# A change to a kernel

A Trainium2 kernel in raw Bass. Each change is traced through the code before it is run; then its result is given, and at the end why.

## The inputs

From the reference program:

~~~python
D_MODEL = 1024
BATCH = 1
SEQ = 256
DEPTH = 2
GRID_W = 64
CTX_LEN = 256
N_MIXERS = 4
EPS = 1e-6
ROPE_THETA = 10000.0
Q_BLOCK = 128
FNET_GROUPS = 8
FNET_GROUP_DIM = D_MODEL // FNET_GROUPS
DIFF_HEAD_DIM = 64
DIFF_HEADS = D_MODEL // (2 * DIFF_HEAD_DIM)
HGRN_EXPAND = 128
HGRN_HEADS = D_MODEL // HGRN_EXPAND
HGRN_HEAD_V = D_MODEL // HGRN_HEADS
HGRN_FORGET_DIM = HGRN_HEADS * HGRN_EXPAND
HGRN_CHUNK = 64
GQA_HEAD_DIM = 128
GQA_Q_HEADS = D_MODEL // GQA_HEAD_DIM
GQA_KV_HEADS = 2
GQA_GROUP = GQA_Q_HEADS // GQA_KV_HEADS
D_FF = -(-8 * D_MODEL // (3 * 256)) * 256
N_FNET_LAYERS = len(range(0, DEPTH, N_MIXERS))
N_DIFF_LAYERS = len(range(1, DEPTH, N_MIXERS))
N_HGRN_LAYERS = len(range(2, DEPTH, N_MIXERS))
N_GQA_LAYERS = len(range(3, DEPTH, N_MIXERS))
DEPTH_2 = 1
N_META = 16
MLA_HEADS = 8
MLA_NOPE = 128
MLA_ROPE = 64
MLA_V = 128
MLA_Q_RANK = 256
MLA_KV_RANK = 256
MLA_WIDTH = MLA_HEADS * MLA_V
ROPE_BASE = 10000.0
NA_HEADS = 16
NA_HEAD_DIM = 64
def setup_inputs(seed=0):
    out = dict(first_inputs(seed))
    for name, value in second_inputs(seed + 1).items():
        if name != "x":
            out[name + "_2"] = value
    return out
def setup_inputs(seed=0):
    import zlib
    import numpy as np
    out = dict(_drawn_inputs(seed))
    spreads = {}
    factors = {'fnet_b_out': 7.473,
     'diff_q_gain': 8.0,
     'diff_k_gain': 8.0,
     'diff_lambda': 2.975,
     'diff_subln_gain': 5.308,
     'norm_w_2': 5.962,
     'q_lat_norm_w_2': 8.0,
     'kv_lat_norm_w_2': 8.0,
     'mla_qn_w_2': 8.0,
     'mla_qpe_w_2': 8.0,
     'mla_kn_w_2': 8.0,
     'mla_kpe_w_2': 8.0,
     'na_q_norm_w_2': 8.0,
     'na_k_norm_w_2': 8.0,
     'na_meta_bias_2': 3.872}
    for name, (base, spread) in spreads.items():
        noise = np.random.default_rng([zlib.crc32(name.encode()), seed]).standard_normal(out[name].shape)
        drawn = base * np.exp(spread * noise) if base else spread * noise
        out[name] = jnp.asarray(drawn.astype(out[name].dtype))
    for name, factor in factors.items():
        out[name] = (out[name] * factor).astype(out[name].dtype)
    return out
~~~

## The kernel

This version passes the check below. Parts that the changes do not touch are left out, as marked.

~~~python
import math
from contextlib import ExitStack
import numpy as np
import concourse.bass as bass
from concourse import mybir
F32 = mybir.dt.float32
F32R = mybir.dt.float32r
ACT = mybir.ActivationFunctionType
ALU = mybir.AluOpType
AX_X = mybir.AxisListType.X
P = 128
D = 1024
KD = D // P
L = 256
# ... lines 15 to 24 left out
N_META = 16
# ... lines 26 to 30 left out
RAW_SLOTS = 4
SPLIT_SLOTS = 4
AHEAD = SPLIT_SLOTS
SLAB = 2048
# ... lines 35 to 43 left out
KEYS = (NEAR + N_META, 2 * N_META + NEAR)
KEYS_AT = (0, NEAR)
# ... lines 46 to 101 left out
    at, out = 0, {}
# ... lines 103 to 107 left out
G = slab_starts()
DQ_G = [G["diff_qv"] + 2 * s for s in range(4)]
DV_G = [G["diff_qv"] + 2 * s + 1 for s in range(4)]
NAV_G = [G["mix"] + 2 * s for s in range(3)] + [G["nav3"]]
# ... lines 112 to 122 left out
    _group.update(first=len(ADA_SLABS), pairs_before=sum(x["n"] for x in ADA_GROUPS[:_g]))
# ... lines 124 to 132 left out
def build(nc, d, out):
    with ExitStack() as ctx:
        def sb(name, shape, dt=F32):
            return ctx.enter_context(nc.sbuf_tensor(name, shape, dt))
        def sem(name):
            return ctx.enter_context(nc.semaphore(name))
        ps = ctx.enter_context(nc.psum_tensor("ps", [P, 8, 512], F32))
        x_lat = sb("x_lat", [P, KD, L])
        x_ctx = sb("x_ctx", [P, KD, LC])
        x_meta = sb("x_meta", [P, KD, N_META])
        HW = L2 + L
# ... lines 144 to 147 left out
        raw = sb("raw", [P, RAW_SLOTS, SLAB])
# ... lines 149 to 155 left out
        nrm = sb("nrm", [P, 2, HW])
        t1 = sb("t1", [P, L2])
# ... lines 158 to 181 left out
        T, at = {}, 0
# ... lines 183 to 185 left out
        def view(at, n, pattern=None, **kw):
# ... lines 187 to 233 left out
        x_ctx_flat = x_ctx[:].rearrange("p k n -> p (k n)")
# ... lines 235 to 237 left out
        wTs = x_ctx_flat[:, 2 * L:4 * L].rearrange("p (c n) -> p c n", c=2)
        wT2 = x_ctx_flat[:, 0:4 * L].rearrange("p (c j n) -> p c j n", c=2, j=2)
        wTm = x_ctx_flat[0:32 + N_META, 4 * L:5 * L]
        def nv_side(rows, at, n):
            if at < 512:
                return tab[rows, ROTARY_AT + at:ROTARY_AT + at + n]
            return x_ctx_flat[rows, 6 * L + at - 512:6 * L + at - 512 + n]
        def nv_of(t, at, n):
            if t < 2:
                return nv_real[:, t, at:at + n]
            return nv_side(slice(0, N_META), at, n)
# ... lines 249 to 255 left out
        def par_of(name, k=0, n=1):
            at = N_ADA + PAR_AT[name] + k
            return par[:, at:at + n]
# ... lines 259 to 272 left out
        landed = [sem(f"slab_landed_{i}") for i in range(RAW_SLOTS)]
# ... lines 274 to 290 left out
        v_ch = sem("dve_chain")
# ... lines 292 to 312 left out
        s_unit = sem("unit_done")
        s_usq = sem("unit_squared")
        s_usum = sem("unit_summed")
# ... lines 316 to 321 stand in the diff
        s_ex = sem("exp_done")
        s_lam = sem("lambda_applied")
# ... lines 324 to 349 left out
        def positive(eng, s, value):
            if type(value) is int and value <= 0:
                return
            eng.wait_ge(s, value)
        def raw_half(at):
            g, half = divmod(at, 2)
            v = raw[:, g % RAW_SLOTS, :]
# ... lines 357 to 377 left out
        def split_half(which, at):
            _, n, k = raw_half(at)
            v = which[:, at % SPLIT_SLOTS, 0:n]
            return v.rearrange("p (k n) -> p k n", k=k) if k > 1 else v
        def round_half(act, q, at):
            act.wait_ge(landed[at // 2 % RAW_SLOTS], 2 * (q - at) + 16 * (at // 2 // RAW_SLOTS + 1))
            positive(act, used, q - SPLIT_SLOTS + 1)
# ... lines 385 to 387 left out
        def split_low(dve, q, at):
            dve.wait_ge(rounded, q + 1)
            for v, place in half_parts(at):
                ins = nc.vector.tensor_tensor(place(wl), v, place(wh).bitcast(F32), ALU.subtract)
# ... lines 392 to 397 stand in the diff
            return which[:, at % SPLIT_SLOTS, 0:k * n].rearrange("p (k n) -> p k n", k=k)
        def product(o, w_hi, w_lo, m_hi, m_lo, first, last, **kw):
# ... lines 400 to 410 left out
        def mod_parts(layer, n, ctx_too):
            sec = 0 if n == 0 else 3
            parts = [(lambda k: x_lat[:, k, :], 0, L, lambda k: gsc[:, layer, n, k, 0:1],
                      lambda k: ada[:, layer, sec * KD + k, 0:1])]
            if ctx_too:
# ... lines 416 to 427 stand in the diff
                    ah, al),
        }
        BASE, SPLIT_BASE, at = {}, {}, 0
        at_s = 0
        for name, (tiles, *_rest) in NORMS.items():
            BASE[name], SPLIT_BASE[name] = at, at_s
            at += tiles
            at_s += tiles if _rest[2] is not None else 0
        ORDER = list(NORMS)
        SUMS = {"ffn0": [(5, 0, NT)], "diff": [(0, 0, NT)], "ffn1": [(7, 0, L)],
# ... lines 438 to 443 left out
        def norm_square(act, name, k):
            _, _, parts, _, _ = NORMS[name]
# ... lines 446 to 450 left out
            elif k >= 2:
                act.wait_ge(s_sum, b + k - 1)
            at = 0
            for src, _, w, _, _ in parts:
                ins = nc.scalar.activation(sq[:, k % 2, at:at + w], src(k), ACT.Square)
                at += w
            ins.then_inc(s_sq, 1)
        def norm_rstd(act, link, name):
            tiles, dim, parts, _, _ = NORMS[name]
            n = sum(p[2] for p in parts)
            act.wait_ge(s_sum, BASE[name] + tiles)
            for bank, a, b in SUMS[name]:
                ins = nc.scalar.activation(rstd[:, 1, a:b], ps[:, bank, 0:b - a], ACT.Ln, bias=eps_c[:, 0:1],
# ... lines 464 to 476 stand in the diff
        def norm_act(act, link, name):
            for k in range(NORMS[name][0]):
                norm_square(act, name, k)
            norm_rstd(act, link, name)
            if NORMS[name][3] is not None:
                norm_round(act, name)
        def norm_dve(dve, name):
            tiles, _, parts, hi, lo = NORMS[name]
            b, sb_ = BASE[name], SPLIT_BASE[name]
            dve.wait_ge(s_rstd, ORDER.index(name) + 1)
            positive(dve, s_h, b)
            def scaled(k):
                if k >= 2:
# ... lines 490 to 496 stand in the diff
                ins.then_inc(s_mul, 1)
            def shifted(k):
                dve.wait_ge(s_mul, b + k + 1)
# ... lines 500 to 507 stand in the diff
                        ins = nc.vector.scalar_tensor_tensor(
                            out=lo[:, k, off:off + w], in0=src, scalar=shift(k) if shift else 0.0,
                            in1=hi[:, k, off:off + w].bitcast(F32), op0=ALU.add, op1=ALU.subtract)
# ... lines 511 to 517 left out
        def squares_added(pool, name):
            n = sum(p[2] for p in NORMS[name][2])
            for k in range(1, N_ADDED):
                pool.wait_ge(s_sq, BASE[name] + k + 1)
                if k == 1:
                    positive(pool, s_sum, BASE[name])
# ... lines 524 to 526 left out
                nc.gpsimd.tensor_tensor(sq_acc[:, 0:n], first, sq[:, k % 2, 0:n], ALU.add).then_inc(s_added, 1)
        def norm_sum(pe, name, k):
            tiles, _, parts, _, _ = NORMS[name]
            if name in GATHERED and k < N_ADDED:
                if k == N_ADDED - 1:
                    pe.wait_ge(s_added, added_before(name, k))
                    bank, a, b = SUMS[name][0]
                    nc.tensor.matmul(ps[:, bank, 0:b - a], T["ones"], sq_acc[:, a:b], start=True, stop=False)\
# ... lines 535 to 537 left out
            for bank, a, b in SUMS[name]:
                ins = nc.tensor.matmul(ps[:, bank, 0:b - a], T["ones"], sq[:, k % 2, a:b], start=(k == 0),
# ... lines 540 to 544 left out
        def unit(kind, q, k, col, cols, width, frees, **kw):
            return dict(kind=kind, q=q, k=k, col=col, cols=cols, w=width, frees=frees, **kw)
        def seg(dst, a, b):
            return (dst, a, b)
        DIFF_UNITS, LAT_UNITS, GATE_UNITS, MLA_UNITS, NA_GATE_UNITS, NA_UNITS = [], [], [], [], [], []
        for h in range(8):
            DIFF_UNITS.append(unit("head", 2 * G["diff_k"] + h, KD, 0, P, NT, 1,
                                   red="half", dim=64, gain="dk", rope=("cos_d", "sin_d", L),
                                   out=[seg(dk[:, h, L:NT], L, NT)], dst=dk[:, h, 0:L]))
        for s in range(4):
            for h in (2 * s, 2 * s + 1):
                DIFF_UNITS.append(unit("head", 2 * DQ_G[s] + h % 2, KD, 0, P, L, 1,
                                       red="half", dim=64, gain="dq", rope=("cos_d", "sin_d", L), out=[],
                                       dst=dq[:, h, :]))
            for t in range(4):
                DIFF_UNITS.append(unit("token", 2 * DV_G[s] + 1, KD, 0, 256, P, 2 * (t == 3), tok=t * P,
                                       dst=dv[:, t, s * 256:(s + 1) * 256]))
        LAT_UNITS.append(unit("head", 2 * G["kpe"] + 1, KD, 0, P, L2, 2, red="half", dim=64,
                              gain="kpe", rope=("cos_m", "sin_m", L2), out=[],
                              dst=[(slice(0, 64), slice(0, L2), kp[0:64, :]),
                                   (slice(64, P), slice(0, L), kp[64:P, N_META:L2]),
                                   (slice(64, P), slice(L, L2), kp[64:P, 0:N_META])]))
        for m in range(2):
            LAT_UNITS.append(unit("copy", 2 * G["lat"] + m, KD, 0, P, L, 1, dst=lat32[:, m, 0:L]))
        for m in range(2):
            LAT_UNITS.append(unit("copy", 2 * G["lat"] + 2 + m, KD, 0, P, L2, 1, dst=lat32[:, m, L:HW]))
        hd = MLA_NOPE + MLA_ROPE
        def query_units(f):
            q = 2 * UQ_G[f // 2] + f % 2
            return [unit("head", q, 2, j * MLA_NOPE, P, L, 0, red="ones", dim=128, gain="qn", rope=None,
                         out=[seg(qn[:, 2 * f + j, :], 0, L)], src=0) for j in range(2)] + \
                   [unit("head", q, 2, 2 * MLA_NOPE, P, L, 1, red="half", dim=64, gain="qpe",
                         rope=("cos_m", "sin_m", L), out=[], dst=qp[:, f, :], src=0)]
        def key_value_units(h2):
            q = 2 * UKV_G[h2 // 2] + h2 % 2
            keys = [unit("head", q, 2, j * 256, P, L2, 0, red="ones", dim=128, gain="kn", rope=None,
                         out=[seg(kn[:, 2 * h2 + j, :], 0, L2)] if j == 0 else
                         [seg(kn[:, 2 * h2 + j, 0:N_META], L, L2), seg(kn[:, 2 * h2 + j, N_META:L2], 0, L)],
                         src=L) for j in range(2)]
            values = [unit("token", q, 2, None, 256, P if t < 2 else N_META, int(t == 2), tok=L + t * P, src=L,
                           dst=mv[:, t, h2 * 256:(h2 + 1) * 256] if t < 2 else
# ... lines 586 to 593 stand in the diff
            second, third = na_v[s][1:]
            ahead = [na_v[s + 1][0]] if s < 2 else []
            if s < 2:
# ... lines 597 to 604 left out
        for m in range(8):
            GATE_UNITS.append(unit("silu", 2 * G["gmla"] + m, KD, 0, P, L, 1, dst=mg[:, m, :]))
        for m in range(8):
            NA_UNITS.append(unit("head", 2 * G["naq"] + m, KD, 0, P, L, 1, red="half",
                                 dim=64, gain="naq", rope=None, out=[seg(nq[:, m, :], 0, L)]))
        for m in range(8):
            NA_UNITS.append(unit("head", 2 * G["nak"] + m, KD, 0, P, L2, 1, red="half",
# ... lines 612 to 624 stand in the diff
                n_unit += 1
                n_mid += not u["frees"]
                u["mid"] = n_mid
                if u["kind"] == "head":
                    u["h"] = n_head
                    n_head += 1
# ... lines 631 to 640 stand in the diff
            for i, u in enumerate(phase):
                u["bank"] = u.get("bank", banks[i % len(banks)])
                u["lag"] = 2 if phase is MLA_UNITS else 1
                u["prev"] = last_in.get(u["bank"])
                last_in[u["bank"]] = u
        ROPED = [u for u in ALL_UNITS if u.get("rope")]
        def unit_out(u):
            bank = u["bank"]
            if u["kind"] == "token":
                return ps[0:u["w"], bank, 0:u["cols"]]
            return ps[0:u["cols"], bank, 0:u["w"]]
        def unit_done(eng, u):
            if u["frees"]:
                eng.wait_ge(used, u["q"] + 1)
            else:
                eng.wait_ge(s_unit, u["mid"])
        def unit_start(pe, u, first_of_half):
            if first_of_half:
                pe.wait_ge(split, u["q"] + 1)
            v = u["prev"]
# ... lines 661 to 675 stand in the diff
                        return tile_of(w, q, 2, 512)[:, k, :].rearrange("p (h two e) -> p h two e", h=2,
                                                                        two=2)[:, :, 1, :]
# ... lines 678 to 682 left out
                nc.tensor.matmul(oo, mh[:, k, tok], cols(wh), start=first, stop=False)
                nc.tensor.matmul(oo, mh[:, k, tok], cols(wl), start=False, stop=False)
                ins = nc.tensor.matmul(oo, ml[:, k, tok], cols(wh), start=False, stop=last)
            elif q == 2 * G["kpe"] + 1:
                at = q - 1 + k // 4
                m = slice(off, off + u["w"])
                ins = product(o, tile_of(wh, at, 4, P)[:, k % 4, :], tile_of(wl, at, 4, P)[:, k % 4, :],
                              mh[:, k, m], ml[:, k, m], first, last)
            else:
# ... lines 692 to 694 left out
                m = slice(off, off + u["w"])
# ... lines 696 to 701 left out
        def units_pe(pe, phase, h_base=None, before=0):
            lag = phase[0]["lag"]
            for i in range(len(phase) + lag):
                if i == 0 and h_base is not None:
                    for u in phase[:2]:
                        unit_start(pe, u, True)
                    for k in range(KD):
                        pe.wait_ge(s_h, h_base + k + 1)
                        for u in phase[:2]:
                            unit_tile(u, k)
                elif before <= i < len(phase) and (i > 1 or h_base is None):
                    unit_start(pe, phase[i], i == 0 or phase[i - 1]["q"] != phase[i]["q"])
                    for k in range(phase[i]["k"]):
                        unit_tile(phase[i], k)
                if i >= lag and phase[i - lag]["kind"] == "head":
                    u = phase[i - lag]
                    h, m = u["h"], u["cols"]
                    pe.wait_ge(s_usq, h + 1)
                    positive(pe, s_urs, h - 1)
                    nc.tensor.matmul(ps[0:m, 3 + h % 2, 0:u["w"]], T[u["red"]][0:m, 0:m],
                                     sq[0:m, h % 2, 0:u["w"]], start=True, stop=True).then_inc(s_usum, 1)
        def halves_after(phase, i):
            halves = []
            if 1 <= i <= len(phase) and phase[i - 1]["frees"] == 2:
                halves.append(phase[i - 1]["q"])
            if i < len(phase) and phase[i]["frees"]:
                halves.append(phase[i]["q"] + 1 - phase[i]["frees"])
            return halves
        def units_act(act, link, phase, halves=True):
            lag = phase[0]["lag"]
            for i in range(len(phase) + lag):
                if i < len(phase):
                    u = phase[i]
                    unit_done(act, u)
                    if u["kind"] == "head":
# ... lines 737 to 743 stand in the diff
                                ins = nc.scalar.activation(place, unit_out(u)[:, c * P:(c + 1) * P], f)
                        else:
                            ins = nc.scalar.activation(u["dst"], unit_out(u), f)
                        ins.then_inc(s_ucp, 1)
                if i >= lag and phase[i - lag]["kind"] == "head":
                    u = phase[i - lag]
                    m, w = u["cols"], u["w"]
                    act.wait_ge(s_usum, u["h"] + 1)
                    positive(act, s_unrm, u["h"] - 1)
                    inverse = rstd[0:m, u["h"] % 2, 0:w]
                    link(nc.scalar.activation(inverse, ps[0:m, 3 + u["h"] % 2, 0:w], ACT.Ln,
                                              bias=eps_c[0:m, 0:1], scale=1.0 / u["dim"]))
# ... lines 756 to 761 stand in the diff
                if i >= lag and phase[i - lag]["kind"] == "head":
                    u = phase[i - lag]
                    m = u["cols"]
                    o = unit_out(u)
                    dve.wait_ge(s_urs, u["h"] + 1)
                    outs = list(u["out"])
                    if u["rope"]:
# ... lines 769 to 772 left out
                        outs.append((nrm[0:m, u["h"] % 2, 0:w], 0, w))
                    for dst, a, b in outs:
                        ins = nc.vector.scalar_tensor_tensor(
                            out=dst, in0=o[:, a:b], scalar=par_of(u["gain"])[0:m, :], in1=rstd[0:m, u["h"] % 2, a:b],
                            op0=ALU.mult, op1=ALU.mult)
                    ins.then_inc(s_unrm, 1)
                if i >= lag and phase[i - lag].get("rope"):
                    u = phase[i - lag]
# ... lines 781 to 783 left out
                    positive(dve, s_urdy, u["r"])
                    tile = nrm[0:m, u["h"] % 2, 0:w]
                    places = u["dst"] if type(u["dst"]) is list else [(slice(0, m), slice(0, w), u["dst"])]
# ... lines 787 to 789 left out
                        mark(nc.vector.tensor_tensor(turned[to], tile[at], T[sin][at, 0:w], ALU.mult))
                    link(nc.vector.tensor_tensor(t1[0:m, 0:w], tile, T[cos][0:m, 0:w], ALU.mult))
# ... lines 792 to 797 stand in the diff
            if done:
                dve.wait_ge(s_urdy, done[-1]["r"] + 1)
# ... lines 800 to 826 left out
        def att_pe(pe, a, tail, last_unit):
            for i in range(a["steps"] + 6):
# ... lines 829 to 840 left out
                if i % 2 == 1 and 0 <= (i - 5) // 2 < a["heads"]:
# ... lines 842 to 844 left out
                    if h == 0:
                        pe.wait_ge(s_ucp, 16)
                    if h % a["pair"] == 0:
                        positive(pe, s_on, a["g0"] + f - 1)
                    part = P // a["pair"]
                    row = h % a["pair"] * part
                    plan = chunk_plan(a["keys"])
                    for j, (_, n) in enumerate(plan):
                        ins = nc.tensor.matmul(o_psum(a, f)[row:row + part, :], values_of(a, h, j, n),
# ... lines 854 to 857 left out
                if 2 <= i < a["steps"] + 2:
                    j0 = i - 2
                    pe.wait_ge(s_w, a["s0"] + j0 + 1)
                    if j0 == 1:
                        pe.wait_ge(s_ucp, 16)
                    positive(pe, s_trc, a["s0"] + j0 - 1)
# ... lines 864 to 873 left out
        def att_act(act, link, a, last_unit):
            diff = a["name"] == "diff"
            for i in range(a["steps"] + 10):
# ... lines 877 to 880 left out
                if i < a["steps"]:
                    for c in range(a["maps"]):
                        act.wait_ge(s_mx, a["s0"] + i + 1)
                        src = ps[:, score_bank(a, i, c), 0:a["keys"]]
# ... lines 885 to 934 left out
        def att_dve(dve, link, mark, a, last_unit):
# ... lines 936 to 940 left out
            def weights(i, inverted):
                j = i % deep
                dve.wait_ge(v_ch, inverted)
                if diff:
# ... lines 945 to 949 left out
                    nc.vector.scalar_tensor_tensor(out=exp[:, j, 0, 0:n], in0=exp[:, j, 1, 0:n],
                                                   scalar=rc[:, j, 1:2], in1=exp[:, j, 0, 0:n],
                                                   op0=ALU.mult, op1=ALU.add).then_inc(s_w, 1)
# ... lines 953 to 1058 left out
        def mla_dve(dve, link, mark):
            for r in range(3):
                link(nc.vector.memset(exm[:, r, L2:PAIR], 0.0))
            for i in range(MLA_STEPS + 6):
# ... lines 1063 to 1074 left out
                if i % 2 == 1 and 0 <= (i - 5) // 2 < 4:
                    f = (i - 5) // 2
                    dve.wait_ge(s_pv, MLA_H0 + f + 1)
                    positive(dve, s_os, MLA_G0 + f - 1)
# ... lines 1079 to 1087 left out
        PART_AT, parts = {}, [(g, k) for g in range(4) for k in range(4)]
        for i, n in zip(range(4, 16), (1, 2, 1, 2, 1, 1, 1, 2, 1, 2, 1, 1)):
            PART_AT[i], parts = parts[:n], parts[n:]
        assert not parts
        ROUND_AT = {2: [-2], 3: [-1], 13: [0], 14: [1], 15: [2], 16: [3]}
        def latent_part(pe, g, k):
# ... lines 1094 to 1108 left out
            elif k == 3:
                ins.then_inc(s_fill, 1)
        def latent_added(dve, g):
# ... lines 1112 to 1116 left out
            nc.vector.tensor_tensor(tile, ps[:, 7, :], tile, ALU.add).then_inc(s_part, 1)
        def na_pe(pe, tail):
            pe.wait_ge(s_gap, 1)
            for i in range(NA_STEPS + 4):
                if i == 2:
                    units_pe(pe, NA_UNITS[-1:])
# ... lines 1123 to 1131 left out
                if 2 <= i < NA_STEPS + 2:
                    j0 = i - 2
# ... lines 1134 to 1140 stand in the diff
                        nc.tensor.transpose(ps[:, 4 + j0 % 2, c * P:(c + 1) * P],
                                            ex3[:, j0 % 3, c, main:main + P], T["ident"])
# ... lines 1143 to 1147 left out
                    latent_part(pe, g, k)
                if i % 2 == 0 and 0 <= (i - 4) // 2 < 8:
# ... lines 1150 to 1155 stand in the diff
                    for c in range(2):
                        nc.tensor.matmul(ps[64 * c:64 * c + 64, 6, 0:L], nv_side(slice(0, 112), head[c].start, NA_DIM),
# ... lines 1158 to 1165 left out
        def na_act(act, link):
            for i in range(NA_STEPS + 5):
                if i == 2:
                    units_act(act, link, NA_UNITS[-1:], False)
# ... lines 1170 to 1193 left out
        def na_dve(dve, link, mark):
            nc.vector.memset(wTs[0:112, :, :], 0.0).then_inc(s_sides, 1)
            dve.wait_ge(s_gap, 2)
            for i in range(NA_STEPS + 6):
# ... lines 1198 to 1200 left out
                if i < NA_STEPS:
                    f, t = divmod(i, 2)
                    n, off = KEYS[t], KEYS_AT[t]
# ... lines 1204 to 1206 left out
                    for c in range(2):
                        if t == 0:
                            dve.wait_ge(s_bias, 2 * f + c + 1)
                        nc.vector.tensor_tensor_reduce(
                            out=ex3[:, i % 3, c, 0:n], in0=ps[:, (i % 2) * 2 + c, 0:n],
                            in1=bias[:, (2 * f + c) % 4, off:off + n], scale=-1.0, scalar=3.0e38,
                            op0=ALU.add, op1=ALU.min, accum_out=nm[:, i % 3, c:c + 1]).then_inc(s_mx, 1)
                if 1 <= i <= NA_STEPS:
                    j = i - 1
                    n = KEYS[j % 2]
                    dve.wait_ge(s_ex, NA_M0 + 2 * (j + 1))
                    dve.wait_ge(v_ch, mark(nc.vector.reciprocal(rc[:, j % 3, 0:2], sm[:, j % 3, 0:2])))
# ... lines 1219 to 1224 stand in the diff
                    if f >= 2:
                        dve.wait_ge(s_os, NA_G0 + f - 1)
                    nc.vector.tensor_tensor(nrm[:, f % 2, 0:L], ps[:, 6, 0:L], ng[:, f, :],
# ... lines 1228 to 1264 left out
        def _(sp):
            def load(g, src, k, n):
                load_slab(sp, g, g, src, k, n)
            sp.dma_start(rows[0:N_PAR, P:2 * P], d["params"]).then_inc(s_rows, 16)
            sp.dma_start(tab[:, 0:FIRST], d["tables"][:, 0:FIRST]).then_inc(s_rows, 16)
            sp.dma_start(rows[0:N_ADA, 0:P], d["b_ada"]).then_inc(s_rows, 16)
            for a, src in enumerate((d["x"], d["ctx"])):
                sp.dma_start(xin[:, 2 * a:2 * a + 2, :], src[0].rearrange("(t p) n -> p t n", p=P))\
                    .then_inc(s_xin[a], 16)
            sp.dma_start(meta_in[0:N_META, :], d["meta_tokens_2"]).then_inc(s_xin[2], 16)
            sp.dma_start(big[:, TRIG_AT:TRIG_AT + FOURIER], d["fourier"]).then_inc(s_four, 16)
            def ada_load(i):
# ... lines 1277 to 1279 left out
                if before:
                    sp.wait_ge(s_adau, before[-1] + 1)
                elif slab["slot"] in ("x0", "x1"):
                    sp.wait_ge(s_f1, KD)
                elif slab["slot"] in ("ab0", "ab1", "tables"):
                    sp.wait_ge(s_f2, KD)
                elif slab["slot"] == "free":
                    sp.wait_ge(s_turn, 1)
                layer, block = divmod(group["at"] + slab["p"] * group["step"], 6 * KD)
                sp.dma_start(ada_slot(slab["slot"]),
# ... lines 1290 to 1297 left out
            for s in range(2):
                sp.wait_ge(s_adau, s + 1)
                fnet_load(s)
            ada_loads(4, 10)
            for s in (2, 3):
                sp.wait_ge(s_adau, 4 + s + 1)
# ... lines 1304 to 1331 left out
            def ffn1(i, t, at):
                for j in range(2):
                    load_slab(sp, G["ffn1_in"] + 2 * t + j, at + j,
                              d["ffn_w_in"][1, :, bass.ds(t * 256 + j * D_FF, 256)], KD, 256)
            ffn1(0, 0, G["ffn1_in"])
            with sp.Fori(0, 5) as i:
# ... lines 1338 to 1346 left out
            def na_value_load(s):
                load(NAV_G[s], w_in[0, :, IN_NAV + s * 256:IN_NAV + (s + 1) * 256], KD, 256)
# ... lines 1349 to 1361 left out
            sp.wait_ge(s_fov, 2)
# ... lines 1363 to 1365 left out
            sp.dma_start(rows_of(0, 0, D), big[:, 0:D]).then_inc(s_out, 16)
            for c in range(2):
                sp.wait_ge(s_fov, 3 + c)
                sp.dma_start(rows_of(1, c * 512, 512), big[:, D + c * 512:D + (c + 1) * 512])\
                    .then_inc(s_out, 16)
            sp.wait_ge(s_out, 48)
        @block.gpsimd
        def _(pool):
# ... lines 1374 to 1376 left out
            def late_both(i, layer, col):
                for j in range(4):
                    if type(i) is int and i == 0:
# ... lines 1380 to 1384 left out
            def late_one(i):
                for j in range(4):
                    for v in range(2):
                        buf = (2 * j + v) % 4
                        if type(i) is int and i == 0 and j < 2:
# ... lines 1390 to 1396 left out
            pool.dma_start(meta_b[:, :], bass.AP(tensor=d["meta_bias"].tensor, offset=0,
                                                 ap=[[0, P], [1, NA_HEADS * N_META]])).then_inc(s_metab, 16)
# ... lines 1399 to 1407 left out
            def side_values(at, n):
                pool.dma_start(nv_side(slice(32, 64), at, n), nv_real[96:P, 0, at:at + n]).then_inc(s_side, 16)
# ... lines 1410 to 1416 stand in the diff
            nc.gpsimd.memset(nkx[:, :, NEAR + N_META:NEAR + 2 * N_META], 0.0).then_inc(s_gap, 1)
            nc.gpsimd.memset(bias[:, :, NEAR + N_META:NEAR + 2 * N_META], MASKED).then_inc(s_gap, 1)
# ... lines 1419 to 1426 left out
            for h in range(NA_HEADS):
                s = h % 4
# ... lines 1429 to 1435 stand in the diff
                    at = RUNS_AT + (NA_HEADS - 1 - h) * RUN + REL_C * (ROWS - 1) + NEAR_C - 1 + t * SHIFT_C
                    run = bass.AP(tensor=big, offset=at, ap=[[13824, P], [-1, NEAR_C], [-REL_C, ROWS]])
                    mask = bass.AP(tensor=tab, offset=sum(list(TABLE_COLS.values())[:N_KEPT - 1]) + t * NEAR_C,
                                   ap=[[KEPT, P], [1, NEAR_C], [0, ROWS]])
                    to = t * (NEAR + 2 * N_META)
                    ins = nc.gpsimd.tensor_tensor(bias[:, s, to:to + NEAR].rearrange("p (c r) -> p c r", r=ROWS),
                                                  run, mask, ALU.add)
                ins.then_inc(s_bias, 1)
        @block.scalar
        def _(act):
            def link(ins):
                a_count[0] += 1
                ins.then_inc(a_ch, 1)
                act.wait_ge(a_ch, a_count[0])
# ... lines 1450 to 1453 left out
            link(nc.scalar.activation(cond[:, :], par_of("c", 0, 2 * KD), ACT.Silu))
# ... lines 1455 to 1470 left out
            for part in range(2):
                c = slice(part * 512, (part + 1) * 512)
# ... lines 1473 to 1496 left out
            for m, q in enumerate(FNET_OUT_Q):
# ... lines 1498 to 1500 left out
                nc.scalar.activation(ex[:, m % 2, 0, :], ps[:, m % 4, :], ACT.Identity, scale=1.0,
                                     bias=par_of("fnet_b", m)).then_inc(s_opa, 1)
# ... lines 1503 to 1509 left out
            def silu_gate(i, j, n, gtile, q):
                act.wait_ge(used, q + 1)
                positive(act, s_act, gtile + 2 * i + j - 1)
                nc.scalar.activation(nrm[:, j, 0:n], ps[:, j, 0:n], ACT.Silu).then_inc(s_silu, 1)
# ... lines 1514 to 1588 left out
            act.wait_ge(s_ucp, LAT_UNITS[-1]["c"] + 1)
# ... lines 1590 to 1605 left out
        def _(dve):
            def link(ins):
                v_count[0] += 1
                ins.then_inc(v_ch, 1)
                dve.wait_ge(v_ch, v_count[0])
# ... lines 1611 to 1634 left out
            def ada_group_out(gi):
# ... lines 1636 to 1638 left out
                nc.vector.tensor_tensor(
# ... lines 1640 to 1642 left out
                    ALU.add).then_inc(s_adav, n)
# ... lines 1644 to 1646 left out
            def late_out():
# ... lines 1648 to 1656 left out
                nc.vector.tensor_tensor(
# ... lines 1658 to 1660 left out
                    ALU.add).then_inc(s_adav, LATE_BOTH + 2 * LATE_ONE)
# ... lines 1662 to 1671 left out
            def add_halves(part):
                c = slice(part * 512, (part + 1) * 512)
                for a in range(2):
                    dve.wait_ge(s_second, 2 * part + a + 1)
# ... lines 1676 to 1678 left out
                    dve.wait_ge(s_halves, 4 * part + 2 * a + 1)
                    nc.vector.scalar_tensor_tensor(out=half_sum[a][:, c], in0=first, scalar=r, in1=half_sum[a][:, c],
                                                   op0=ALU.mult, op1=ALU.add).then_inc(s_halves, 1)
# ... lines 1682 to 1693 left out
            def inner_scaled(g):
# ... lines 1695 to 1702 left out
                nc.vector.scalar_tensor_tensor(out=first, in0=ada[:, 0, g:g + 2, :], scalar=math.sqrt(L / P),
                                               in1=first, op0=ALU.mult, op1=ALU.add).then_inc(s_f1s, 2)
            def outer_split(g):
# ... lines 1706 to 1714 left out
                nc.vector.tensor_tensor(m[:, :, L - 1:P:-1], cos[:, :, 1:P], sin, ALU.add).then_inc(s_f2d, 1)
# ... lines 1716 to 1904 left out
            for b in range(4):
# ... lines 1906 to 1911 left out
                nc.vector.tensor_tensor(big[:, b * 512:(b + 1) * 512], ps[:, b, :],
                                        x_tok[:, b // 2, b % 2 * 512:(b % 2 + 1) * 512], ALU.add).then_inc(s_fov, 1)
        @block.tensor
        def _(pe):
# ... lines 1916 to 2133 left out
            def ffn0_turn(i, at, h_base=None, between=None):
                first = i * 4 + q
                positive(pe, s_silu, i * 2)
                half_ffn(first, at, NT, 0, h_base, between)
                positive(pe, s_act, i * 2)
                half_ffn(first + 2, at + 2, NT, 2, between=(lambda: ada_turn(4)) if h_base is not None else None)
# ... lines 2140 to 2157 left out
            pe.wait_ge(s_ucp, 14)
# ... lines 2159 to 2171 left out
            def ffn1_turn(i, at, h_base=None):
                first = i * 4 + q1
                positive(pe, s_silu, i * 2 + KF)
                half_ffn(first, at, L, 0, h_base)
                positive(pe, s_act, i * 2 + KF)
# ... lines 2177 to 2196 left out
            pe.wait_ge(s_xta, 1)
            units_pe(pe, MLA_UNITS)
# ... lines 2199 to 2204 stand in the diff
                    u = NA_GATE_UNITS[i - MLA_STEPS]
                    unit_start(pe, u, True)
# ... lines 2207 to 2210 left out
            units_pe(pe, NA_UNITS[:-1])
            pe.wait_ge(s_unrm, max(u["h"] for u in NA_UNITS if u["kind"] == "head") + 1)
            pe.wait_ge(s_ucp, NA_GATE_UNITS[-1]["c"] + 1)
# ... lines 2214 to 2241 left out
def kernel(**inputs):
# ... lines 2243 to 2259 left out
    arrays = {
        "tables": kept, "fourier": fourier, "params": params, "b_ada": flat("b_ada", N_ADA, P),
        "meta_bias": flat("na_meta_bias_2", NA_HEADS * N_META),
# ... lines 2263 to 2269 left out
    d = {n[3:]: nc.dram_tensor(n, a.shape, mybir.dt.from_np(a.dtype), kind="ExternalInput").ap()
         for n, a in arrays.items()}
    out = nc.dram_tensor("out_0", (1, L, D), F32, kind="ExternalOutput").ap()
# ... lines 2273 to 2275 left out
~~~

## The check

Each version is built for the chip and then run in the instruction-level simulator with its race detector on. The run must end, and the outputs must be finite and agree with the reference within bounds. A version can fail by a data race, a semaphore race, a deadlock, NaN or inf, wrong values, a read of memory that it has not written, or a refusal by the build. The simulator fills memory that was never written with NaN and refuses most reads of bytes that still belong to an earlier tile.

## Change 1, to the kernel above

~~~diff
--- before.py
+++ after.py
@@ -316,6 +316,7 @@
         s_urs = sem("unit_rstd")
         s_unrm = sem("unit_normed")
         s_ucp = sem("unit_copied")
+        s_meta = sem("meta_values_summed")
         s_urdy = sem("unit_ready")
         s_sc = sem("scores_done")
         s_mx = sem("row_max")
@@ -392,6 +393,9 @@
             ins.then_inc(split, 1)
         def load_slab(sp, g, at, src, k, n):
             positive(sp, split, 2 * (g - RAW_SLOTS + 1))
+            for u in META_UNITS:
+                if type(g) is int and u["q"] // 2 == g - RAW_SLOTS:
+                    unit_done(sp, u)
             sp.dma_start(raw[:, at % RAW_SLOTS, 0:k * n].rearrange("p (k n) -> p k n", k=k),
                          src.rearrange("(k p) n -> p k n", p=P)).then_inc(landed[at % RAW_SLOTS], 16)
         def tile_of(which, at, k, n):
@@ -416,12 +420,14 @@
                 parts.append((lambda k: x_ctx[:, k, :], L, LC, lambda k: gsc[:, layer, n, k, 1:2],
                               lambda k: ada[:, layer, sec * KD + k, 1:2]))
             return parts
+        def meta_of(k):
+            return x_meta[:, k, :]
         NORMS = {
             "ffn0": (KD, D, mod_parts(0, 1, True), hh, hl),
             "diff": (KD, D, mod_parts(1, 0, True), hh, hl),
             "ffn1": (KD, D, mod_parts(1, 1, False), hh, hl),
             "second": (KD, D, [(lambda k: x_lat[:, k, :], 0, L, lambda k: par_of("norm_w", k), None),
-                               (lambda k: x_meta[:, k, :], L, N_META, lambda k: par_of("norm_w", k), None)],
+                               (meta_of, L, N_META, lambda k: par_of("norm_w", k), None)],
                        hh, hl),
             "lat": (2, MLA_RANK, [(lambda k: lat32[:, k, 0:L], 0, L, lambda k: par_of("q_lat", k), None),
                                   (lambda k: lat32[:, k, L:HW], L, L2, lambda k: par_of("kv_lat", k), None)],
@@ -464,13 +470,15 @@
                                            scale=1.0 / dim)
             link(ins)
             nc.scalar.activation(rstd[:, 0, 0:n], rstd[:, 1, 0:n], ACT.Exp, scale=-0.5).then_inc(s_rstd, 1)
+        def norm_place(src, k, at, w):
+            return src(k) if src is meta_of else nrm[:, k % 2, at:at + w]
         def norm_round(act, name):
             tiles, _, parts, hi, _ = NORMS[name]
             for k in range(tiles):
                 act.wait_ge(s_mul, BASE[name] + k + 1)
                 at = 0
-                for _, off, w, _, shift in parts:
-                    ins = nc.scalar.activation(hi[:, k, off:off + w], nrm[:, k % 2, at:at + w], ACT.Identity,
+                for src, off, w, _, shift in parts:
+                    ins = nc.scalar.activation(hi[:, k, off:off + w], norm_place(src, k, at, w), ACT.Identity,
                                                bias=shift(k) if shift else 0.0)
                     at += w
                 ins.then_inc(s_hh, 1)
@@ -490,7 +498,7 @@
                     dve.wait_ge(s_h, b + k - 1)
                 at = 0
                 for src, _, w, scale, _ in parts:
-                    ins = nc.vector.scalar_tensor_tensor(out=nrm[:, k % 2, at:at + w], in0=src(k),
+                    ins = nc.vector.scalar_tensor_tensor(out=norm_place(src, k, at, w), in0=src(k),
                                                          scalar=scale(k), in1=rstd[:, 0, at:at + w],
                                                          op0=ALU.mult, op1=ALU.mult)
                     at += w
@@ -500,8 +508,8 @@
                 if hi is not None:
                     dve.wait_ge(s_hh, sb_ + k + 1)
                 at = 0
-                for _, off, w, _, shift in parts:
-                    src = nrm[:, k % 2, at:at + w]
+                for part, off, w, _, shift in parts:
+                    src = norm_place(part, k, at, w)
                     if hi is None:
                         ins = nc.vector.tensor_scalar(h32[:, k, off:off + w], src, shift(k), None, ALU.add)
                     else:
@@ -586,8 +594,8 @@
                            [mv[32 * c:32 * c + N_META, 2, (2 * h2 + c) * P:(2 * h2 + c + 1) * P] for c in range(2)]) for t in range(3)]
             return keys + values
         def na_value_units(s):
-            return [unit("token", 2 * NAV_G[s] + 1, KD, 0, 256, P if t < 2 else N_META, 2 * (t == 2), tok=t * P,
-                         dst=nv_of(t, s * 256, 256)) for t in range(3)]
+            return [unit("token" if t < 2 else "meta", 2 * NAV_G[s] + 1, KD, 0, 256, P if t < 2 else N_META,
+                         2 * (t == (1 if s < 3 else 2)), tok=t * P, dst=nv_of(t, s * 256, 256)) for t in range(3)]
         na_v = [na_value_units(s) for s in range(4)]
         MLA_UNITS.append(na_v[0][0])
         for s in range(4):
@@ -612,13 +620,13 @@
                                  dim=64, gain="nak", rope=None,
                                  out=[seg(nkx[:, m, NEAR:NEAR + N_META], L, L2), seg(nkx[:, m, 0:NEAR], 0, NEAR),
                                       seg(nkx[:, m, NEAR + 2 * N_META:], L - NEAR, L)]))
-        for u, bank in zip(na_v[3], (5, 6, 5)):
+        for u, bank in zip(na_v[3], (6, 5, 6)):
             NA_UNITS.append(dict(u, bank=bank))
         for m in range(8):
             NA_GATE_UNITS.append(unit("silu", 2 * G["gna"] + m, KD, 0, P, L, 1, dst=ng[:, m, :]))
         DIFF_UNITS[-2]["bank"], DIFF_UNITS[-1]["bank"] = 6, 5
         PHASES = [DIFF_UNITS, LAT_UNITS, GATE_UNITS, MLA_UNITS, NA_GATE_UNITS, NA_UNITS]
-        n_unit = n_head = n_rope = n_copy = n_mid = 0
+        n_unit = n_head = n_rope = n_copy = n_mid = n_meta = 0
         for phase in PHASES:
             for u in phase:
                 u["u"] = n_unit
@@ -631,10 +639,14 @@
                     if u["rope"]:
                         u["r"] = n_rope
                         n_rope += 1
+                elif u["kind"] == "meta":
+                    u["v"] = n_meta
+                    n_meta += 1
                 else:
                     u["c"] = n_copy
                     n_copy += 1
         ALL_UNITS = [u for phase in PHASES for u in phase]
+        META_UNITS = [u for u in ALL_UNITS if u["kind"] == "meta"]
         last_in = {}
         for phase in PHASES:
             banks = (0, 1, 2, 5, 6, 7) if phase is MLA_UNITS else (0, 1, 2)
@@ -661,15 +673,20 @@
             if v:
                 if v["kind"] == "head":
                     pe.wait_ge(s_unrm, v["h"] + 1)
+                elif v["kind"] == "meta":
+                    pe.wait_ge(s_meta, v["v"] + 1)
                 else:
                     pe.wait_ge(s_ucp, v["c"] + 1)
         def unit_tile(u, k):
             mh, ml = (ah, al) if "src" in u else (hh, hl)
             off = u.get("src", 0)
-            o = unit_out(u)
             q = u["q"]
             first, last = k == 0, k == u["k"] - 1
-            if u["kind"] == "token":
+            o = unit_out(u) if u["kind"] != "meta" else None
+            if u["kind"] == "meta":
+                ins = nc.tensor.matmul(ps[32 * (k % 4):32 * (k % 4) + N_META, u["bank"], 0:256], x_meta[:, k, :],
+                                       raw[:, q // 2 % RAW_SLOTS, k * 256:(k + 1) * 256], start=(k < 4), stop=(k >= 4))
+            elif u["kind"] == "token":
                 tok = slice(u["tok"], u["tok"] + u["w"])
                 if u["col"] is None:
                     def cols(w):
@@ -737,7 +754,7 @@
                         positive(act, s_usum, u["h"] - 1)
                         nc.scalar.activation(sq[0:u["cols"], u["h"] % 2, 0:u["w"]], unit_out(u),
                                              ACT.Square).then_inc(s_usq, 1)
-                    else:
+                    elif u["kind"] != "meta":
                         f = ACT.Silu if u["kind"] == "silu" else ACT.Copy
                         if type(u["dst"]) is list:
                             for c, place in enumerate(u["dst"]):
@@ -756,6 +773,14 @@
                     nc.scalar.activation(inverse, inverse, ACT.Exp, scale=-0.5).then_inc(s_urs, 1)
                 for q in halves_after(phase, i) if halves else ():
                     round_next(act, q)
+        def meta_summed(dve, link, u):
+            unit_done(dve, u)
+            part = [ps[32 * j:32 * j + N_META, u["bank"], 0:256] for j in range(4)]
+            so_far = [t1[32 * j:32 * j + N_META, 0:256] for j in range(4)]
+            link(nc.vector.tensor_copy(so_far[1], part[0]))
+            for j in (1, 2):
+                link(nc.vector.tensor_tensor(so_far[j + 1], part[j], so_far[j], ALU.add))
+            nc.vector.tensor_tensor(u["dst"], part[3], so_far[3], ALU.add).then_inc(s_meta, 1)
         def units_dve(dve, link, mark, phase):
             lag = phase[0]["lag"]
             for i in range(len(phase) + lag):
@@ -792,6 +817,8 @@
                     for r, n, place in places:
                         ins = nc.vector.tensor_tensor(place, t1[r, n], turned[r, n], ALU.add)
                     ins.then_inc(s_urdy, 1)
+                if i < len(phase) and phase[i]["kind"] == "meta":
+                    meta_summed(dve, link, phase[i])
                 for q in halves_after(phase, i):
                     split_next(dve, q)
             done = [u for u in phase if u.get("rope")]
@@ -1134,7 +1161,7 @@
                     main, side, n = (0, P, 48) if j0 % 2 == 0 else (64, 0, 64)
                     pe.wait_ge(s_w, NA_S0 + j0 + 1)
                     if j0 == 1:
-                        pe.wait_ge(s_ucp, NA_UNITS[-1]["c"] + 1)
+                        pe.wait_ge(s_ucp, NA_UNITS[-2]["c"] + 1)
                     if j0 >= 2:
                         pe.wait_ge(s_trc, NA_S0 + j0 - 1)
                     for c in range(2):
@@ -1150,6 +1177,8 @@
                     f = (i - 4) // 2
                     pe.wait_ge(s_trc, NA_S0 + 2 * f + 2)
                     pe.wait_ge(s_side, 96 if f < 6 else 144)
+                    if f == 0:
+                        pe.wait_ge(s_meta, 4)
                     if f >= 1:
                         pe.wait_ge(s_on, NA_G0 + f)
                     head = [slice((2 * f + c) * NA_DIM, (2 * f + c + 1) * NA_DIM) for c in range(2)]
@@ -1219,6 +1248,8 @@
                     nc.vector.tensor_tensor(ex3[:, j % 3, :, 0:n], ex3[:, j % 3, :, 0:n],
                                             bass.AP(tensor=rc, offset=2 * (j % 3), ap=[[6, P], [1, 2], [0, n]]),
                                             ALU.mult).then_inc(s_w, 1)
+                if i == 2:
+                    meta_summed(dve, link, NA_UNITS[-1])
                 if i % 2 == 1 and 0 <= (i - 5) // 2 < 8:
                     f = (i - 5) // 2
                     dve.wait_ge(s_pv, NA_H0 + f + 1)
@@ -1410,7 +1441,8 @@
                 pool.dma_start(nv_side(slice(64, 96), at, n), nv_real[0:32, 1, at:at + n]).then_inc(s_side, 16)
                 pool.dma_start(nv_side(slice(96, 96 + N_META), at, n), nv_side(slice(0, N_META), at, n))\
                     .then_inc(s_side, 16)
-            pool.wait_ge(s_ucp, na_v[2][2]["c"] + 1)
+            pool.wait_ge(s_ucp, na_v[2][1]["c"] + 1)
+            pool.wait_ge(s_meta, 3)
             side_values(0, 512)
             side_values(512, 256)
             pool.wait_ge(s_on, ATT["mla"]["g0"] + ATT["mla"]["groups"])
@@ -1429,7 +1461,8 @@
                 if h >= 4 and h % 2 == 0:
                     pool.wait_ge(s_mx, na_max_done(h - 3))
                 if h == 8:
-                    pool.wait_ge(s_ucp, NA_UNITS[-1]["c"] + 1)
+                    pool.wait_ge(s_ucp, NA_UNITS[-2]["c"] + 1)
+                    pool.wait_ge(s_meta, 4)
                     side_values(768, 256)
                 nc.gpsimd.tensor_copy(bias[:, s, NEAR:NEAR + N_META], meta_b[:, h * N_META:(h + 1) * N_META])
                 for t in range(2):
@@ -2199,6 +2232,7 @@
             pe.wait_ge(s_urdy, ROPED[-1]["r"] + 1)
             pe.wait_ge(s_unrm, max(u["h"] for u in MLA_UNITS if u["kind"] == "head") + 1)
             pe.wait_ge(s_ucp, max(u["c"] for u in MLA_UNITS if "c" in u) + 1)
+            pe.wait_ge(s_meta, 3)
             def mla_tail(i):
                 if MLA_STEPS <= i < MLA_STEPS + 3:
                     pe.wait_ge(s_ex, MLA_M0 + 2 * MLA_STEPS)
~~~

### Trace

1. Hunks in order.
 - New semaphore `s_meta`.
 - `load_slab`: SP waits `unit_done` of the meta unit whose slab is `g - RAW_SLOTS`.
 - `meta_of`, `norm_place`: the normalised meta columns of "second" go in place into `x_meta` instead of `nrm`; `norm_round`, `scaled` and `shifted` follow.
 - `na_value_units`: t=2 becomes kind "meta"; for s<3, t=1 frees both halves; for s=3, t=2 does.
 - Banks of `na_v[3]` change from (5,6,5) to (6,5,6).
 - Numbering `v`, list `META_UNITS`; `unit_start` waits `s_meta` where the bank's previous unit is meta.
 - `unit_tile`: fp32 matmul of `x_meta` by `raw` into four quadrants.
 - `units_act` skips meta; DVE `meta_summed` uses `t1`.
 - Waits in `na_pe`, GpSimd and PE after MLA are moved to `s_meta` or to `NA_UNITS[-2]`.

2. The in-place norm. ACT reads `x_meta` for squares; `norm_rstd` waits `s_sum` for all 8 tiles before DVE starts scaling, so the old values are consumed. `scaled(k)` has `in0=src(k)` and `out` on the same bytes, elementwise. ACT rounds after `s_mul`; DVE forms `lo = x_meta - hi` after `s_hh`. `shift` is None, so both scalars are 0.0. The identity test `src is meta_of` holds because the tuple stores that function. Later PE reads follow the `s_h` waits of the first consumer of this norm, which come after `s_mul`.

3. The matmul. Stationary operand [128,16], moving operand [128,256], both fp32, output 16 rows at partition 32*(k%4). For k=0..3 start is True in quadrants 0..3; for k=4..7 start is False in the same quadrants. Would start at k=1 clear k=0's bits? The Trainium skill's PSUM page says the zero region is the bank times the quadrants written, so the groups stay separate. The output is 256 fp32 columns, 1 KiB of a bank. `raw` with n=256 holds tile k at k*256, and `q // 2 % RAW_SLOTS` is the slot that `load` filled. Using `raw` unsplit in fp32 gives the full product.

4. Is `raw` alive? Slab g+4 reuses the slot. Its load waits `split >= 2*(g+1)` and now also `unit_done(sp, u)`: `s_unit >= mid` for s<3, `used >= q+1` for s=3. `n_mid += not u["frees"]` counts t0 and t2 in list order for s<3, matching PE's order. Landing is covered: `unit_start` waits `split`, behind which ACT waited `landed`. The loads that meta needs are older than g+4, so the printed waits give no cycle.

5. Early freeing. t1 with frees 2 releases halves q-1 and q. Meta reads no split slot, so the release is safe for data. Could a unit between `second` and `third` free a lower q and upset the count? The placement lines are left out. t1 is now the last reader of the split slab.

6. The sum. Trip 0: `so_far[1] = part[0]`, PSUM partitions 0–15 to SBUF 32–47. j=1: part[1]+so_far[1] at partition 32, into 64. j=2: at 64, into 96. Last: part[3]+so_far[3] at 96, into `u["dst"]` at partition 0. All four parts count once. Each instruction has one PSUM input, and its SBUF input starts in the same quadrant. A shifted output is already used by `turned[to]` from `tile[at]`. Read after write is covered by `link`.

7. Reuse of `t1`. A rope step ends with `tensor_tensor(place, t1[r, n], turned[r, n], ALU.add)` marked by `s_urdy`; the next rope waits `positive(dve, s_urdy, u["r"])` before rewriting `t1`. `meta_summed` waits only `unit_done`, a PE event. With lag 2, a qpe unit at p is roped in iteration p+2; a meta unit at p+2 would overwrite `t1[32:48]` directly behind that add. Does this race? It is write-after-read on one engine. The skill's ScalarE/VectorE queues are strict FIFO, and the VectorE page says that the next op does not start until the pipe empties; its warning concerns read-after-write. The read stream is therefore consumed before the copy writes, though no semaphore says so. Whether the two units sit two apart lies in unprinted lines. This stays a residual risk.

8. The other direction: the final add reads `so_far[3]` and a later rope rewrites `t1`. The same FIFO argument applies; the next meta reaches partitions 96–111 only after two `link` waits.

9. MLA flow. DVE iteration i waits for meta i. PE issues unit i ahead of the reduction of i-2, and its bank's previous unit is about six back, so neither engine waits on the other's later work. A previous unit of kind meta is awaited by `s_meta >= v+1`. After the phase PE waits `s_meta` 3, one for each of s=0..2.

10. NA banks. t0 is in bank 6, t1 in 5, meta in 6. Meta's `prev` is t0, so PE waits its `s_ucp`. At i=3, j0=1 transposes into bank 5; the wait is on `NA_UNITS[-2]`, t1, the right unit. PV first writes bank 6 at i=4, f=0, behind `s_meta` 4. Scores use banks 0–3, the i=2 transpose bank 4, latent parts bank 7.

11. NA deadlock. DVE at i=2 does maximum 2, weights 1, then `meta_summed`; PE's meta unit precedes its step-2 transposes. PE at i=2 needs `s_w` for j0=0, issued by DVE at i=1. GpSimd waits `s_meta` 4 only at h=8, while DVE at i=2 needs heads 2 and 3. No cycle. ACT's `units_act` merely waits `used`.

12. Side values. GpSimd waits t1's `s_ucp` and `s_meta` 3 before copying rows 0:16; the last block waits `s_meta` 4. That covers both writers, ACT and DVE. No printed line reads "c" of a meta unit: the maximum tests `"c" in u`.

13. Weighing. No certain fault shows. The riskiest new access is the first `t1` write in `meta_summed`, closed by DVE's in-order execution and not by a wait; if the detector counts same-engine write-after-read, a data race would come first. The bank 6 reuse is closed by `pe.wait_ge(s_meta, 4)`. A pass is the likelier forecast.

Verdict before the run: it passes the check (chance of passing: 62 in 100).

### Result

The version failed with a data race.

~~~text
RaceCondition: Single-core race (core 0)
WRITE(t1) without proper synchronization with prior op READ(t1) which is DVE instruction #945, but this WRITE is only synchronized with DVE instructions through #944.
Prior Instruction I-5181 : DVE TensorTensor wait:S[dve_chain]>=154 out=[dt.float32@big_set+2304:[[13824, 128], [1, 256]]] in=[dt.float32@t1_set:[[272, 128], [1, 256]], dt.float32@big_set+2304:[[13824, 128], [1, 256]]] op=AluOpType.add  update:S[unit_ready]++1
Current Instruction I-5189 : DVE TensorCopy wait:S[unit_done]>=22 out=[dt.float32@t1_set+8704:[[272, 16], [1, 256]]] in=[dt.float32@ps_set+512:[[4096, 16], [1, 256]]]  update:S[dve_chain]++1
~~~

## Trying a fix

Step 7 named this fault and trusted DVE order. Rope add I-5181 (#945, reading `t1`, raising `unit_ready`) precedes copy I-5189, whose `unit_done` wait proves nothing past #944. `meta_summed` must await every earlier rope's `s_urdy`; step 8's reverse reuse needs the final add's `s_meta`.

~~~diff
--- before.py
+++ after.py
@@ -775,4 +775,5 @@
                     round_next(act, q)
         def meta_summed(dve, link, u):
+            positive(dve, s_urdy, sum(v["u"] + v["lag"] <= u["u"] for v in ROPED))
             unit_done(dve, u)
             part = [ps[32 * j:32 * j + N_META, u["bank"], 0:256] for j in range(4)]
@@ -782,4 +783,5 @@
                 link(nc.vector.tensor_tensor(so_far[j + 1], part[j], so_far[j], ALU.add))
             nc.vector.tensor_tensor(u["dst"], part[3], so_far[3], ALU.add).then_inc(s_meta, 1)
+            dve.wait_ge(s_meta, u["v"] + 1)
         def units_dve(dve, link, mark, phase):
             lag = phase[0]["lag"]
~~~

A rope at unit p runs in trip p plus lag, before that trip's meta sum, so the new count names exactly the ropes DVE has already issued: it closes the read of `t1` and cannot wait on later work. The `s_meta` wait follows its own increment. Arithmetic and space are unchanged. The remaining risk is a race on `x_meta`, the value tiles or a bank in left-out lines that the first stop hid; a pass is likelier. Chance of passing: 77 in 100.

The patched version passed the check.

The run confirms the first hunk's wait on `s_urdy`, which cures the reported fault; it was not run on a chip. No run tested either hunk alone, but only the first orders the reported pair. "step 8's reverse reuse needs the final add's `s_meta`" guesses at left-out lines: the rope's wait for `nrm` likely covers that add already. The second wait thus likely over-orders.

## Why change 1 failed

The message gives the rule that decides the case: this race detector wants a write after a read on the same engine, here DVE, ordered by a wait or an explicit drain. In the kernel before the change, the printed `t1` writer in this phase was the rope, guarded by `positive(dve, s_urdy, u["r"])`.

Only the checker objects, likely. By the VectorE page's model, an instruction whose output starts in another quadrant than the last SBUF output is held until earlier ones finish: the add's output starts at partition 0, the copy's at 32.

The trace in hindsight. Step 7 went wrong. It found the exact pair and, though it kept a residual risk, leaned on queue order: "The read stream is therefore consumed before the copy writes, though no semaphore says so." Queue order does not satisfy the check, and the step quoted the pipe-empty sentence without the page's continuation that a next op that is not held starts earlier.

Step 8 used the same argument for the final add's read of `so_far[3]` against a later rope's write to `t1`. That argument is no better there, but the conclusion likely holds: before the rope rewrites `t1` it reads `nrm`, which DVE writes after that final add, so the wait for that write, which likely lies in lines left out, would cover the add too. Beyond the point where change 1's run stopped, this was not run by itself, since the patched version adds a wait on `s_meta` there. Its remark on the next meta holds through the `link` waits.

Step 13 ranked the right access as riskiest and named the condition under which a data race would come first, but it still took in-order execution as closing the access and forecast a pass.

To carry over. When a change borrows an existing scratch tile for a new step on the same DVE queue, find the semaphore that the tile's last reader raises and check that the new first write waits for it or for an event that comes after that read is done; for this race detector queue order alone is not enough.
